# A change to a kernel

A Trainium2 kernel in raw Bass. Each change is traced through the code before it is run; then its result is given, and at the end why.

## The inputs

From the reference program:

~~~python
D_MODEL = 1024
BATCH = 1
SEQ = 256
DEPTH = 1
N_META = 16
CHUNK = 128
PAD = CHUNK - N_META
CONF_WIDTH = D_MODEL
CONF_KERNEL = 31
SSM_INNER = 2 * D_MODEL
SSM_HEAD_DIM = 64
SSM_HEADS = SSM_INNER // SSM_HEAD_DIM
SSM_GROUPS = 4
SSM_STATE = 128
SSM_CONV = 7
XBC_WIDTH = SSM_INNER + 2 * SSM_GROUPS * SSM_STATE
N_BRANCHES = 2
N_EXPERTS = 16
CAPACITY_FACTOR = 2
EXPERT_FF = 2 * D_MODEL
OFF_CONF = 0
OFF_Z = OFF_CONF + 2 * CONF_WIDTH
OFF_XBC = OFF_Z + SSM_INNER
OFF_DT = OFF_XBC + XBC_WIDTH
OFF_GATE = OFF_DT + 2 * SSM_HEADS
IN_WIDTH = OFF_GATE + N_BRANCHES * D_MODEL
EPS = 1e-6
GLA_HEADS = 4
GLA_DK = 64
GLA_DV = 128
GLA_GATE_RANK = 16
GLA_GATE_TEMP = 16.0
GLA_CHUNK = 64
SWA_HEADS = 8
SWA_KV_HEADS = 2
SWA_HEAD_DIM = 64
SWA_WINDOW = 128
SWA_BLOCK = 128
PEER_HEADS = 8
PEER_N_KEYS = 128
PEER_N_EXPERTS = PEER_N_KEYS * PEER_N_KEYS
PEER_QUERY_DIM = 256
PEER_TOPK = 16
PEER_TOKEN_BLOCK = 128
RMS_EPS = 1e-6
GLA_QK_WIDTH = GLA_HEADS * GLA_DK
def setup_inputs(seed=0):
    out = dict(first_inputs(seed))
    for name, value in second_inputs(seed + 1).items():
        if name != "x":
            out[name + "_2"] = value
    return out
def setup_inputs(seed=0):
    import zlib
    import numpy as np
    out = dict(_drawn_inputs(seed))
    spreads = {}
    factors = {'b_conf_dw': 3.736,
     'conf_ln_g': 6.147,
     'conf_ln_b': 6.094,
     'b_ssm_conv': 3.054,
     'ssm_d': 6.537,
     'w_ssm_norm': 4.605,
     'w_norm_ffn': 3.852,
     'norm1_g_2': 7.273,
     'norm2_g_2': 64.0,
     'b_gla_alpha_2': 8.0,
     'gla_norm_g_2': 24.645,
     'swa_sinks_2': 40.28,
     'swa_norm_g_2': 64.0,
     'final_g_2': 8.111}
    for name, (base, spread) in spreads.items():
        noise = np.random.default_rng([zlib.crc32(name.encode()), seed]).standard_normal(out[name].shape)
        drawn = base * np.exp(spread * noise) if base else spread * noise
        out[name] = __import__('jax').numpy.asarray(drawn.astype(out[name].dtype))
    for name, factor in factors.items():
        out[name] = (out[name] * factor).astype(out[name].dtype)
    return out
~~~

## The kernel

This version passes the check below. Parts that the changes do not touch are left out, as marked.

~~~python
from contextlib import ExitStack
import concourse.bass as bass
from concourse import mybir
P = 128
F32 = mybir.dt.float32
F32R = mybir.dt.float32r
U32 = mybir.dt.uint32
ACT = mybir.ActivationFunctionType
ALU = mybir.AluOpType
AX_X = mybir.AxisListType.X
D = 1024
KT = D // P
SEQ = 256
# ... lines 14 to 167 left out
def in_projection(nc, s):
    w = s.w
    BANKS = 4
# ... lines 171 to 204 left out
    with nc.Block() as block:
# ... lines 206 to 209 left out
        def _(pe):
            for i, (kind, m, unit, c) in enumerate(tiles):
                for at, ready, src, bank, done in ((SUM_AT, conf_done, s.conf, 4, summed), (VAR_AT, squared, squares, 5, var)):
                    if (kind, m) == at:
# ... lines 214 to 218 left out
                if i >= BANKS:
                    pe.wait_ge(evacuated, i - BANKS + 1)
                bank = s.ps[:, i % BANKS, :]
# ... lines 222 to 232 left out
        def _(act):
# ... lines 234 to 237 left out
            for i, (kind, m, unit, c) in enumerate(tiles):
# ... lines 239 to 251 left out
                src = s.ps[:, i % BANKS, 0:T]
                if kind == "a":
                    ins = act.activation(s.cpad[:, m, CONF_PAD:CONF_PAD + T], src, ACT.Copy)
# ... lines 255 to 258 left out
                elif kind == "x":
                    ins = act.activation(s.xpad[:, m, SSM_PAD:SSM_PAD + T], src, ACT.Copy)
# ... lines 261 to 266 left out
                else:
                    for j, (t0, n) in enumerate(TT):
                        ins = act.activation(s.dt_raw[0:n, j, :], s.ps[0:n, i % BANKS, j * 64:j * 64 + 64], ACT.Copy)
# ... lines 270 to 326 left out
SCANS = (FWD, BWD)
SCAN_COLS = [sum(n for _, n, _ in scan) for scan in SCANS]
DECAYS = 4
def ssd_prepare(nc, s):
# ... lines 331 to 353 left out
    with nc.Block() as block:
        @block.vector
        def _(dve):
# ... lines 357 to 365 left out
            for g in range(GROUPS):
                dve.wait_ge(cb, 3 * (g + 1))
                for j, (t0, n) in enumerate(TT):
                    for scan, mask, off in ((FWD, s.upto, 0), (BWD, s.since, SCAN_COLS[0])):
                        c0, width, at = scan[j]
                        last = dve.tensor_tensor(s.cb[0:n, g, off + at:off + at + width],
# ... lines 372 to 378 left out
        def _(act):
            for j, (t0, n) in enumerate(TT):
                for q in range(IT // 4):
                    i = 4 * j + q
                    act.wait_ge(xt, i + 1)
                    act.activation(s.x_tok[0:n, j, 512 * q:512 * q + 512], s.ps[0:n, 5 + i % 3, :], ACT.Copy)\
# ... lines 385 to 415 left out
def ssd_scan(nc, s):
# ... lines 417 to 451 left out
    with nc.Block() as block:
# ... lines 453 to 456 left out
        def _(pe):
# ... lines 458 to 465 left out
            for i in range(PASSES):
                h, d = i // 2, i % 2
                for r, at in enumerate(ADA_PASSES):
                    if i in at:
                        ada_products(pe, r, at.index(i))
# ... lines 471 to 478 left out
                for j, (t0, n) in enumerate(TT):
                    c0, width, at = SCANS[d][j]
                    last = pe.matmul(out[:, c0:c0 + width], xd(i)[0:n, j, :], s.decays[i % DECAYS][0:n, at:at + width],
# ... lines 482 to 487 left out
        def _(act):
            def scale_x(i):
# ... lines 490 to 492 left out
                for j, (t0, n) in enumerate(TT):
                    last = act.activation(xd(i)[0:n, j, :], s.x_tok[0:n, j, 64 * h:64 * h + 64], ACT.Copy,
# ... lines 495 to 498 left out
            for i in range(PASSES):
                h, d = i // 2, i % 2
                if i in (at.stop + 3 for at in ADA_PASSES):
                    r = i // 22
                    act.wait_ge(ada_done, r + 1)
                    for j in range(4):
                        act.activation(s.modrow[32 * j:32 * j + 1, r, :], s.ps[32 * j:32 * j + 1, 6 + r % 2, :],
                                       ACT.Copy).then_inc(ada_row, 1)
# ... lines 507 to 524 left out
        def _(dve):
# ... lines 526 to 531 left out
            def exponents(i):
# ... lines 533 to 536 left out
                for j, (t0, n) in enumerate(TT):
                    c0, width, at = SCANS[d][j]
                    dve.tensor_scalar(s.decays[i % DECAYS][0:n, at:at + width], s.ps[0:n, i % ROWS, c0:c0 + width],
# ... lines 540 to 554 left out
def project(nc, s, name, units, tiles, src, n, evacuate):
    BANKS = 8
# ... lines 557 to 560 left out
    with nc.Block() as block:
# ... lines 562 to 565 left out
        def _(pe):
            for i, (unit, c, width) in enumerate(tiles):
                wt = s.w.wait(pe, unit)
                if i >= BANKS:
                    pe.wait_ge(out, i - BANKS + 1)
                for k in range(kt):
                    last = pe.matmul(s.ps[0:width, i % BANKS, 0:n], wt[:, k, c:c + width], src[:, k, :],
# ... lines 573 to 575 left out
        def _(dve):
            for i, (_, _, width) in enumerate(tiles):
                dve.wait_ge(tiled, i + 1)
                evacuate(dve, i, s.ps[0:width, i % BANKS, 0:n]).then_inc(out, 1)
# ... lines 580 to 598 left out
def route(nc, s):
# ... lines 600 to 605 left out
    with nc.Block() as block:
# ... lines 607 to 611 left out
        def _(pe):
# ... lines 613 to 645 left out
            for half in range(2):
                for m in range(KT):
                    i = KT * half + m
                    if i >= 3:
                        pe.wait_ge(gathered_out, i - 2)
                    for j, (t0, n) in enumerate(TT):
                        for part in (s.tok_hi, s.tok_lo):
                            last = pe.matmul(s.ps[:, 5 + i % 3, 0:SLOTS // 2], part[0:n, j, P * m:P * m + P],
                                             s.onehot[0:n, j, SLOTS // 2 * half:SLOTS // 2 * (half + 1)],
# ... lines 655 to 657 left out
        def _(act):
            for j, (t0, n) in enumerate(TT):
                for q in range(2):
                    i = 2 * j + q
                    act.wait_ge(tok, i + 1)
                    act.activation(s.tok_hi[0:n, j, 512 * q:512 * q + 512], s.ps[0:n, 5 + i % 3, :], ACT.Copy)\
# ... lines 664 to 666 left out
            for half in range(2):
                for m in range(KT):
                    i = KT * half + m
                    act.wait_ge(gathered, i + 1)
                    act.activation(s.picked[:, m, SLOTS // 2 * half:SLOTS // 2 * (half + 1)],
                                   s.ps[:, 5 + i % 3, 0:SLOTS // 2], ACT.Copy).then_inc(gathered_out, 1)
            act.wait_ge(gathered_out, 2 * KT)
        @block.vector
        def _(dve):
# ... lines 676 to 697 left out
            for r in range(ROUNDS):
                at = slice(8 * r, 8 * r + 8)
                link(dve.max(s.top[:, at], s.work[:, :]))
                link(dve.max_index(s.top_at[:, at], s.top[:, at], s.work[:, :]))
                if r + 1 < ROUNDS:
                    link(dve.match_replace(s.work[:, :], s.top[:, at], s.work[:, :], -1.0))
# ... lines 704 to 710 left out
            for j in range(3):
                for half in range(2):
                    last = dve.tensor_scalar(s.onehot[:, j, SLOTS // 2 * half:SLOTS // 2 * (half + 1)],
                                             s.ps[:, 3 + half, 0:SLOTS // 2], s.row[:, j:j + 1], None, ALU.is_equal)
# ... lines 715 to 730 left out
def experts(nc, s):
# ... lines 732 to 743 left out
    with nc.Block() as block:
# ... lines 745 to 764 left out
        def _(pe):
            for sem in (products, turned, down, scattered):
                pe.sem_inc(sem, FIRST)
            with pe.Fori(0, EXPERTS) as e:
# ... lines 769 to 777 left out
                for c in range(2):
# ... lines 779 to 784 left out
                    for j in range(2):
                        wd = arrived(pe, e, 8 + 2 * c + j).rearrange("p (q n) -> p q n", q=4)
                        for q in range(4):
                            for half in range(2):
                                last = pe.matmul(s.ps[HALF * half:HALF * half + CAP, 5, :],
                                                 s.hidden_t[:, c, q, HALF * j:HALF * j + CAP],
                                                 wd[:, q, 512 * half:512 * half + 512],
# ... lines 792 to 801 left out
        def _(act):
            with act.Fori(0, EXPERTS) as e:
# ... lines 804 to 809 left out
                act.activation(s.y[:, :], s.ps[0:PAIR, 5, :], ACT.Copy).then_inc(y_out, 1)
# ... lines 811 to 837 left out
QT = SEQ // P
SWA_HEADS = 8
def by_tokens(nc, s):
# ... lines 841 to 844 left out
    with nc.Block() as block:
# ... lines 846 to 849 left out
        def _(pe):
# ... lines 851 to 855 left out
            for j in range(QT):
# ... lines 857 to 862 left out
        def _(act):
            for j in range(QT):
                act.wait_ge(done, 2 * j + 1)
                act.activation(s.v_gla[:, j, :], s.ps[:, 2 * j, :], ACT.Copy)
                act.wait_ge(done, 2 * j + 2)
                act.activation(s.v_swa[:, j, :], s.ps[:, 2 * j + 1, 0:P], ACT.Copy).then_inc(out, 1)
            act.activation(s.r_gla[:, :, :], s.r_gla[:, :, :], ACT.Silu)
            act.wait_ge(out, QT)
# ... lines 871 to 879 left out
def linear_attention(nc, s):
    cum, names = s.cum, ("refs", "q_in", "q_exp", "q_out", "k_in", "k_exp", "k_out", "scores", "masked", "o", "o_copied",
                         "squared", "summed", "std", "done")
    refs, q_in, q_exp, q_out, k_in, k_exp, k_out, scores, masked, o_done, o_out, squared, summed, std, done = (
        s.sem(f"gla_{k}") for k in names)
    tiles = [(b, j) for b in range(GLA_BLOCKS) for j in range(QT) if GLA_BLOCK * (b + 1) > P * j]
    with nc.Block() as block:
        @block.vector
        def _(dve):
# ... lines 889 to 918 left out
            for h in range(GLA_HEADS):
                dve.wait_ge(scores, h + 1)
                dve.tensor_tensor(s.sc_gla[:, h, :, :], s.ps[:, h, :].rearrange("p (j t) -> p j t", j=QT),
# ... lines 922 to 931 left out
        def _(pool):
            pool.memset(s.causal[:, :, :], 1.0).then_inc(done, 1)
            pool.wait_ge(done, 1)
            pool.affine_select(out=s.causal[:, :, :], in_=s.causal[:, :, :], compare_op=ALU.is_ge, fill=0.0,
                               base=0, pattern=[[-P, QT], [1, SEQ]], channel_multiplier=-1).then_inc(done, 1)
        @block.scalar
        def _(act):
# ... lines 939 to 943 left out
            for h in range(GLA_HEADS):
                act.wait_ge(o_done, h + 1)
                act.activation(s.sq_gla[:, SEQ * h:SEQ * h + SEQ], s.ps[:, 4 + h % 2, 0:SEQ], ACT.Square).then_inc(squared, 1)
                act.activation(s.cat[:, h, :], s.ps[:, 4 + h % 2, 0:SEQ], ACT.Copy).then_inc(o_out, 1)
# ... lines 948 to 951 left out
        def _(pe):
            pe.wait_ge(refs, 1)
            pe.wait_ge(q_out, 1)
            for h in range(GLA_HEADS):
# ... lines 956 to 964 left out
                last.then_inc(scores, 1)
            for h in range(GLA_HEADS):
# ... lines 967 to 969 left out
                for j in range(QT):
                    last = pe.matmul(s.ps[:, 4 + h % 2, 0:SEQ], s.v_gla[:, j, GLA_DV * h:GLA_DV * h + GLA_DV],
                                     s.sc_gla[:, h, j, :], start=j == 0, stop=j == QT - 1)
# ... lines 973 to 977 left out
def window_attention(nc, s):
    PARTS = ((0, P, P), (P, 2 * P, 0))
    names = ("consts", "far", "scores", "maxed", "exp", "normed", "turned", "copied", "o", "o_out", "shift")
    consts, far, scores, maxed, exped, normed, turned, copied, o_done, o_out, shift = (s.sem(f"swa_{k}") for k in names)
    W = 3 * P
    with nc.Block() as block:
# ... lines 984 to 989 left out
                               base=P, pattern=[[-1, 2 * P]], channel_multiplier=1).then_inc(consts, 1)
            pool.wait_ge(consts, 2)
            pool.affine_select(out=s.dist[:, :], in_=s.dist[:, :], compare_op=ALU.is_ge, fill=-NEG,
                               base=-1, pattern=[[1, 2 * P]], channel_multiplier=-1).then_inc(far, 1)
        @block.tensor
        def _(pe):
            for h in range(SWA_HEADS):
                r, m = 64 * (h // 4), h % 4
                pe.matmul(s.ps[:, h, 0:P], s.q_swa[r:r + 64, m, 0:P], s.k_swa[r:r + 64, 0:P], start=True, stop=True)
                pe.matmul(s.ps[:, h, P:W], s.q_swa[r:r + 64, m, P:SEQ], s.k_swa[r:r + 64, 0:SEQ],
                          start=True, stop=True).then_inc(scores, 1)
            def turn(h):
                pe.wait_ge(normed, h + 1)
                if h >= 2:
                    pe.wait_ge(copied, h - 1)
                for q in range(3):
                    last = pe.matmul(s.ps[:, h % 2, P * q:P * q + P], s.sc_swa[:, h, P * q:P * q + P], s.ident[:, :],
                                     is_transpose=True, start=True, stop=True)
                last.then_inc(turned, 1)
            turn(0)
            for h in range(SWA_HEADS):
                r, m = 64 * (h // 4), h % 4
                if h + 1 < SWA_HEADS:
                    turn(h + 1)
                pe.wait_ge(copied, h + 1)
                out, v = s.ps[r:r + 64, 4 + m, :], s.v_swa
                pe.matmul(out[:, 0:P], v[:, 0, r:r + 64], s.p_t[:, h % 2, 0:P], start=True, stop=True)
                pe.matmul(out[:, P:SEQ], v[:, 0, r:r + 64], s.p_t[:, h % 2, P:2 * P], start=True, stop=False)
                pe.matmul(out[:, P:SEQ], v[:, 1, r:r + 64], s.p_t[:, h % 2, 2 * P:W], start=False, stop=True)\
                  .then_inc(o_done, 1)
        @block.vector
        def _(dve):
            link = lambda ins: s.dve.link(dve, ins)
            dve.wait_ge(far, 1)
            for h in range(SWA_HEADS):
                dve.wait_ge(scores, h + 1)
                for c, n, c0 in PARTS:
                    last = dve.scalar_tensor_tensor(s.sc_swa[:, h, c:c + n], s.dist[:, c0:2 * P],
                                                    -(2.0 ** -(h + 1)), s.ps[:, h, c:c + n], ALU.mult, ALU.add)
            link(last)
            for q, (c, n, _) in enumerate(PARTS):
                last = dve.tensor_reduce(s.max_swa[:, q, :], s.sc_swa[:, :, c:c + n], AX_X, ALU.max)
            link(last)
            for q in range(2):
                last = dve.tensor_tensor(s.max_swa[:, q, :], s.max_swa[:, q, :], s.col("sinks"), ALU.max)
            link(last)
            for q in range(2):
                last = dve.tensor_tensor(s.sink[:, q, :], s.col("sinks"), s.max_swa[:, q, :], ALU.subtract)
            link(last)
            dve.tensor_scalar(s.max_swa[:, :, :], s.max_swa[:, :, :], -1.0, None, ALU.mult).then_inc(maxed, 1)
            dve.wait_ge(exped, 1)
            link(dve.tensor_tensor(s.sum_swa[:, :, :], s.sum_swa[:, :, :], s.sink[:, :, :], ALU.add))
            link(dve.reciprocal(s.sum_swa[:, :, :], s.sum_swa[:, :, :]))
            for h in range(SWA_HEADS):
                for q, (c, n, _) in enumerate(PARTS):
                    last = dve.tensor_scalar(s.sc_swa[:, h, c:c + n], s.sc_swa[:, h, c:c + n],
                                             s.sum_swa[:, q, h:h + 1], None, ALU.mult)
                last.then_inc(normed, 1)
            for m in range(4):
                dve.wait_ge(o_done, m + 5)
                last = dve.tensor_copy(s.cat[:, 4 + m, :], s.ps[:, 4 + m, 0:SEQ])
            link(last)
        @block.scalar
        def _(act):
            act.wait_ge(maxed, 1)
            act.activation(s.sink[:, :, :], s.sink[:, :, :], ACT.Exp)
            for h in range(SWA_HEADS):
                for q, (c, n, _) in enumerate(PARTS):
                    last = act.activation(s.sc_swa[:, h, c:c + n], s.sc_swa[:, h, c:c + n], ACT.Exp,
                                          bias=s.max_swa[:, q, h:h + 1], accum_out=s.sum_swa[:, q, h:h + 1])
            last.then_inc(exped, 1)
            for h in range(SWA_HEADS):
                act.wait_ge(turned, h + 1)
                if h >= 2:
                    act.wait_ge(o_done, h - 1)
                act.activation(s.p_t[:, h % 2, :], s.ps[:, h % 2, 0:W], ACT.Copy).then_inc(copied, 1)
KEYS = 128
PEER_HEADS = 8
TOPK = 16
LISTS = PEER_HEADS * TOPK
# ... lines 1070 to 1091 stand in the diff
                wt = w.wait(pe, u_q + m // 4)
                if m >= BANKS:
                    pe.wait_ge(query_out, m - BANKS + 1)
                for k in range(KT):
                    last = pe.matmul(s.ps[:, m % BANKS, 0:SEQ], wt[:, k, P * (m % 4):P * (m % 4) + P], s.m2[:, k, :],
                                     start=k == 0, stop=k == KT - 1)
                last.then_inc(query, 1)
                if m:
                    score(m - 1)
            score(QUERIES - 1)
            for b in range(BATCHES):
                pe.wait_ge(lists, b + 1)
                for j in range(QT):
                    for q in range(3):
                        last = pe.matmul(s.ps[HALF * b:HALF * b + HALF, j, P * q:P * q + P],
                                         s.lists[:, b, q, HALF * j:HALF * j + HALF], s.ident[:, :],
                                         start=True, stop=True)
# ... lines 1109 to 1131 stand in the diff
                rows = slice(HALF * b, HALF * b + HALF)
                for j in range(QT):
                    act.activation(s.lists_t[rows, :, P * j:P * j + P],
                                   s.ps[rows, j, 0:3 * P].rearrange("p (q t) -> p q t", q=3), ACT.Copy).then_inc(turned_out, 1)
            act.wait_ge(turned_out, BATCHES * QT)
        @block.vector
        def _(dve):
            link = link_of(dve)
            def top16(values, best, where):
                n = len(values)
                for i in range(n):
                    last = dve.max(best[i][:, 0:8], values[i])
                link(last)
                for i in range(n):
                    last = dve.max_index(where[i][:, 0:8], best[i][:, 0:8], values[i])
                link(last)
                for i in range(n):
                    last = dve.match_replace(values[i], best[i][:, 0:8], values[i], -3.0e38)
                link(last)
                for i in range(n):
                    last = dve.max(best[i][:, 8:16], values[i])
                link(last)
# ... lines 1154 to 1168 stand in the diff
                link(dve.tensor_tensor(s.cand[:, :, :, :], v1.unsqueeze(3).to_broadcast(shape),
                                       v2.unsqueeze(2).to_broadcast(shape), ALU.add))
                flat = s.cand[:, :, :, :].rearrange("p h a b -> p h (a b)")
                gate = s.lists[:, b, 2, :].rearrange("p (h k) -> p h k", h=PEER_HEADS)
                top16([flat[:, h, :] for h in range(PEER_HEADS)], [gate[:, h, :] for h in range(PEER_HEADS)],
                      [s.pair[:, h, :] for h in range(PEER_HEADS)])
                dve.tensor_scalar(s.half_i[:, 0, :, :], s.pair[:, :, :], 4, None, ALU.logical_shift_right)
                link(dve.tensor_scalar(s.half_i[:, 1, :, :], s.pair[:, :, :], TOPK - 1, None, ALU.bitwise_and))
                link(dve.tensor_copy(s.half_f[:, :, :, :], s.half_i[:, :, :, :]))
                link(dve.tensor_copy(s.first[:, :], gate[:, :, 0:1].rearrange("p h o -> p (h o)")))
                dve.tensor_tensor(gate, gate, s.first[:, :].unsqueeze(2).to_broadcast([P, PEER_HEADS, TOPK]), ALU.subtract)\
                   .then_inc(shifted, 1)
                for q in range(2):
                    hit = s.cand[:, :, :, :]
                    link(dve.tensor_tensor(hit.rearrange("p h k a -> p (h k) a"),
                                           s.half_f[:, q, :, :].rearrange("p h k -> p (h k)").unsqueeze(2).to_broadcast([P, LISTS, TOPK]),
                                           s.iota[:, 0:TOPK].unsqueeze(1).to_broadcast([P, LISTS, TOPK]), ALU.is_equal))
                    link(dve.tensor_tensor(hit, hit, s.place_f[:, PEER_HEADS * q:PEER_HEADS * (q + 1), :].unsqueeze(2)
                                           .to_broadcast(shape), ALU.mult))
                    link(dve.tensor_reduce(s.lists[:, b, q, :], hit.rearrange("p h k a -> p (h k) a"), AX_X, ALU.add))
                dve.wait_ge(exped, b + 1)
                link(dve.tensor_reduce(s.first[:, :], gate, AX_X, ALU.add))
                link(dve.reciprocal(s.first[:, :], s.first[:, :]))
                dve.tensor_tensor(gate, gate, s.first[:, :].unsqueeze(2).to_broadcast([P, PEER_HEADS, TOPK]), ALU.mult)\
                   .then_inc(lists, 1)
TOKENS = 4
BANKS_W = 4
BODY = BANKS_W * TOKENS
def peer_weights(nc, s):
    e1, e2, gate = (s.lists_t[:, q, :] for q in range(3))
    hot1, gated, hot2, product, out, m2_hi, m2_lo = (
        s.sem(f"weights_{k}") for k in ("hot1", "gated", "hot2", "product", "out", "m2_hi", "m2_lo"))
    shape = [P, TOKENS, KEYS]
    with nc.Block() as block:
        @block.sync
        def _(sp):
            for q in range(PEER_SLOTS):
                sp.dma_start(s.v_rows[:, q, :], s.d["peer_v"][:, q, :]).then_inc(s.v_in[q], 16)
            sp.wait_ge(m2_lo, 1)
            for q in range(PEER_SLOTS):
                sp.dma_start(s.u_rows[:, q, :], s.d["peer_u"][q]).then_inc(s.u_in[q], 16)
        @block.vector
        def _(dve):
            dve.wait_ge(m2_hi, 1)
            dve.tensor_tensor(s.m2_lo[:, :, :], s.m2, s.m2_hi[:, :, :].bitcast(F32), ALU.subtract).then_inc(m2_lo, 1)
            with dve.Fori(0, SEQ // BODY) as g:
                for b in range(BANKS_W):
                    dve.wait_ge(product, BANKS_W * g + b + 1)
                    at = bass.ds(g * BODY + b * TOKENS, TOKENS)
                    for hot, e, sem in ((s.hot1, e1, hot1), (s.hot2, e2, hot2)):
                        dve.tensor_tensor(hot[:, b, :, :], s.iota[:, 0:KEYS].unsqueeze(1).to_broadcast(shape),
                                          e[:, at].unsqueeze(2).to_broadcast(shape), ALU.is_equal).then_inc(sem, 1)
        @block.gpsimd
        def _(pool):
            with pool.Fori(0, SEQ // BODY) as g:
                for b in range(BANKS_W):
                    pool.wait_ge(hot1, BANKS_W * g + b + 1)
                    pool.tensor_tensor(s.hot1[:, b, :, :], s.hot1[:, b, :, :],
                                       gate[:, bass.ds(g * BODY + b * TOKENS, TOKENS)].unsqueeze(2).to_broadcast(shape),
                                       ALU.mult).then_inc(gated, 1)
        @block.tensor
        def _(pe):
            pe.sem_inc(product, BANKS_W)
            with pe.Fori(0, SEQ // BODY) as g:
                for b in range(BANKS_W):
                    pe.wait_ge(gated, BANKS_W * g + b + 1)
                    pe.wait_ge(hot2, BANKS_W * g + b + 1)
                    pe.wait_ge(out, BANKS_W * g + b + 1)
                    for t in range(TOKENS):
                        last = pe.matmul(s.ps[:, b, P * t:P * t + P], s.hot1[:, b, t, :], s.hot2[:, b, t, :],
                                         start=True, stop=True)
                    last.then_inc(product, 1)
        @block.scalar
        def _(act):
            act.activation(s.m2_hi[:, :, :], s.m2, ACT.Copy).then_inc(m2_hi, 1)
            act.sem_inc(out, BANKS_W)
            with act.Fori(0, SEQ // BODY) as g:
                for b in range(BANKS_W):
                    act.wait_ge(product, BANKS_W * g + b + 1 + BANKS_W)
                    act.activation(s.weight[:, bass.ds(g * BODY + b * TOKENS, TOKENS), :],
                                   s.ps[:, b, :].rearrange("p (t e) -> p t e", t=TOKENS), ACT.Copy).then_inc(out, 1)
# ... lines 1250 to 1252 left out
def peer_experts(nc, s):
# ... lines 1254 to 1270 left out
    def v_products(pe, g, q, stop=False):
# ... lines 1272 to 1274 left out
        for a, v, sem in ((s.act_hi, s.v_hi, act_lo), (s.act_lo, s.v_hi, v_lo), (s.act_hi, s.v_lo, None)):
            for j in range(QT):
                for half in range(2):
                    last = pe.matmul(s.ps[:, 4 + 2 * j + half, :], a[:, q % 2, P * j:P * j + P],
                                     v[:, 512 * half:512 * half + 512], start=False, stop=stop and sem is None,
# ... lines 1280 to 1283 left out
    def upper_u(act, g, q):
        arrived(act, s.u_in, g, q)
        act.activation(s.u_hi[:, :], s.u_rows[:, q % PEER_SLOTS, :], ACT.Copy).then_inc(u_hi, 1)
# ... lines 1287 to 1290 left out
    with nc.Block() as block:
# ... lines 1292 to 1321 left out
        def _(act):
            def key(g, q, last=False):
# ... lines 1324 to 1329 left out
                act.activation(s.act_hi[:, q % 2, :], s.act2[:, q % 2, :], ACT.Copy).then_inc(act_hi, 1)
                arrived(act, s.v_in, g, q)
                act.wait_ge(used, i + FIRST)
                act.activation(s.v_hi[:, :], s.v_rows[:, q % PEER_SLOTS, :], ACT.Copy).then_inc(v_hi, 1)
# ... lines 1334 to 1340 left out
            for bank in range(4):
                act.activation(s.y2[:, bank // 2, 512 * (bank % 2):512 * (bank % 2) + 512], s.ps[:, 4 + bank, :],
                               ACT.Copy).then_inc(y_out, 1)
# ... lines 1344 to 1367 left out
def peer_residual(nc, s):
    turned, added = s.sem("resid_turned"), s.sem("resid_added")
    with nc.Block() as block:
        @block.tensor
        def _(pe):
            for k in range(KT):
                for j in range(QT):
# ... lines 1375 to 1384 left out
def second_block(nc, s, opener, first_part):
    mod = lambda i: s.mod[:, KT * i:KT * i + KT]
    u0 = s.in2_first
    with ExitStack() as stage:
# ... lines 1389 to 1391 left out
        s.v_gla, s.v_swa = sb("v_gla", [P, QT, 512]), sb("v_swa", [P, QT, P])
# ... lines 1393 to 1407 left out
        with ExitStack() as inner:
            sb = opener(inner)
            s.ref, s.keys = sb("ref", [P, 2 * GLA_BLOCKS]), sb("keys", [P, 2, KEPT[-1]])
            s.sc_gla, s.causal = sb("sc_gla", [P, GLA_HEADS, QT, SEQ]), sb("causal", [P, QT, SEQ])
# ... lines 1412 to 1423 left out
    with ExitStack() as stage:
        sb = opener(stage)
        s.q_peer, s.peer_keys = sb("q_peer", [P, 2 * PEER_HEADS, SEQ]), sb("peer_keys", [P, 2, KEYS])
        s.keys_in = start_load(nc, s, "keys", s.peer_keys[:, :, :], s.d["peer_keys"].rearrange("a d n -> d a n"))
        s.peer_s = sb("peer_s", [P, QT, 2 * PEER_HEADS, KEYS])
        s.best, s.place = (sb(k, [P, QT, 2 * PEER_HEADS, TOPK], dt) for k, dt in (("best", F32), ("place", U32)))
        s.place_f, s.cand = sb("place_f", [P, 2 * PEER_HEADS, TOPK]), sb("cand", [P, PEER_HEADS, TOPK, TOPK])
        s.pair, s.half_i = sb("pair", [P, PEER_HEADS, TOPK], U32), sb("half_i", [P, 2, PEER_HEADS, TOPK], U32)
        s.half_f, s.first = sb("half_f", [P, 2, PEER_HEADS, TOPK]), sb("first", [P, PEER_HEADS])
        s.lists = sb("lists", [P, QT, 3, LISTS])
        peer_lists(nc, s)
    first_part.close()
    with ExitStack() as stage:
# ... lines 1437 to 1441 left out
        s.y2 = flat[:, 0:QT * D].rearrange("p (j n) -> p j n", j=QT)
# ... lines 1443 to 1456 left out
def build_program(nc, d, out):
    s = Core()
    s.nc, s.d, s.out = nc, d, out
    with ExitStack() as whole:
# ... lines 1461 to 1463 left out
        s.sem = lambda name: whole.enter_context(nc.semaphore(name))
        s.ps = whole.enter_context(nc.psum_tensor("ps", [P, 8, 512], F32))
# ... lines 1466 to 1485 left out
        with ExitStack() as mixer:
# ... lines 1487 to 1497 left out
            with ExitStack() as stage:
# ... lines 1499 to 1506 left out
                flat, at = s.u[:, :, :].rearrange("p k t -> p (k t)"), 0
                cut = {}
                for k, n in (("dt", 192), ("a", 192), ("neg_cs", 192), ("a_exp", 64), ("csT", T), ("xd", 4 * 192), ("c_act", KT)):
                    cut[k], at = flat[:, at:at + n], at + n
# ... lines 1511 to 1593 left out
def layout(x):
# ... lines 1595 to 1629 left out
    arrays["peer_keys"] = np.stack([np.asarray(x["peer_keys_1_2"])[0].T, np.asarray(x["peer_keys_2_2"])[0].T])
# ... lines 1631 to 1642 left out
~~~

## The check

Each version is built for the chip and then run in the instruction-level simulator with its race detector on. The run must end, and the outputs must be finite and agree with the reference within bounds. A version can fail by a data race, a semaphore race, a deadlock, NaN or inf, wrong values, a read of memory that it has not written, or a refusal by the build. The simulator fills memory that was never written with NaN and refuses most reads of bytes that still belong to an earlier tile.

## Change 1, to the kernel above

~~~diff
--- before.py
+++ after.py
@@ -1070,22 +1070,24 @@
 def peer_lists(nc, s):
     link_of = lambda dve: (lambda ins: s.dve.link(dve, ins))
     w, u_q = s.w, s.in2_first + 7
-    BANKS, GROUP, BATCHES = 4, 4, 2
+    BANKS, BATCHES = 4, 2
     QUERIES = 2 * PEER_HEADS
     names = ("query", "query_out", "scores", "scores_out", "shifted", "exp", "lists", "turned", "turned_out")
     query, query_out, scores, scores_out, shifted, exped, lists, turned, turned_out = (s.sem(f"peer_{k}") for k in names)
+    def scores_at(h, j):
+        return s.ps[:, 4 + h % 4, 2 * P * j:2 * P * j + 2 * P]
     with nc.Block() as block:
         @block.tensor
         def _(pe):
             def score(m):
-                g, half = m // GROUP, m % 2
+                h, half = m // 2, m % 2
                 pe.wait_ge(query_out, m + 1)
-                if g >= 2:
-                    pe.wait_ge(scores_out, QT * (g - 1))
+                if h >= 4:
+                    pe.wait_ge(scores_out, QT * (h - 3))
                 for j in range(QT):
-                    last = pe.matmul(s.ps[:, 4 + 2 * (g % 2) + j, P * (m % GROUP):P * (m % GROUP) + P],
-                                     s.q_peer[:, m, P * j:P * j + P], s.peer_keys[:, half, :], start=True, stop=True)
-                if m % GROUP == GROUP - 1:
+                    last = pe.matmul(scores_at(h, j)[:, P * half:P * half + P], s.q_peer[:, m, P * j:P * j + P],
+                                     s.peer_keys[:, half, :], start=True, stop=True)
+                if half:
                     last.then_inc(scores, 1)
             pe.wait_ge(s.keys_in, 16)
             for m in range(QUERIES):
@@ -1109,23 +1111,22 @@
                 last.then_inc(turned, 1)
         @block.scalar
         def _(act):
-            def scores_of(g):
-                act.wait_ge(scores, g + 1)
+            def scores_of(h):
+                act.wait_ge(scores, h + 1)
                 for j in range(QT):
-                    act.activation(s.peer_s[:, j, :, :].rearrange("p (a h) n -> p h a n", a=2)[:, 2 * g:2 * g + 2],
-                                   s.ps[:, 4 + 2 * (g % 2) + j, :].rearrange("p (h a n) -> p h a n", h=2, a=2),
-                                   ACT.Copy).then_inc(scores_out, 1)
+                    act.activation(s.peer_s[:, j, :, :].rearrange("p (a h) n -> p h a n", a=2)[:, h],
+                                   scores_at(h, j).rearrange("p (a n) -> p a n", a=2), ACT.Copy).then_inc(scores_out, 1)
             def exp_of(b):
                 act.wait_ge(shifted, b + 1)
                 act.activation(s.lists[:, b, 2, :], s.lists[:, b, 2, :], ACT.Exp).then_inc(exped, 1)
             for m in range(QUERIES):
                 act.wait_ge(query, m + 1)
                 act.activation(s.q_peer[:, m, :], s.ps[:, m % BANKS, 0:SEQ], ACT.Copy).then_inc(query_out, 1)
-                if m % GROUP == 0 and m:
-                    scores_of(m // GROUP - 1)
+                if m % 2 == 0 and m:
+                    scores_of(m // 2 - 1)
                 if m == QUERIES - 2:
                     exp_of(0)
-            scores_of(QUERIES // GROUP - 1)
+            scores_of(PEER_HEADS - 1)
             exp_of(1)
             for b in range(BATCHES):
                 act.wait_ge(turned, b + 1)
@@ -1154,15 +1155,15 @@
                 for i in range(n):
                     last = dve.max_index(where[i][:, 8:16], best[i][:, 8:16], values[i])
                 link(last)
-            def best_of(g):
-                dve.wait_ge(scores_out, QT * (g + 1))
-                at = [(j, half, h) for j in range(QT) for half in range(2) for h in (0, 1)]
-                where = [PEER_HEADS * half + 4 * j + 2 * (g % 2) + h for j, half, h in at]
-                top16([s.peer_s[:, j, PEER_HEADS * half + 2 * g + h, :] for j, half, h in at],
-                      [s.best[:, g // 2, i, :] for i in where], [s.place[:, g // 2, i, :] for i in where])
+            def best_of(h):
+                dve.wait_ge(scores_out, QT * (h + 1))
+                at = [(j, half) for j in range(QT) for half in range(2)]
+                where = [PEER_HEADS * half + 4 * j + h % 4 for j, half in at]
+                top16([s.peer_s[:, j, PEER_HEADS * half + h, :] for j, half in at],
+                      [s.best[:, h // 4, i, :] for i in where], [s.place[:, h // 4, i, :] for i in where])
             for b in range(BATCHES):
-                best_of(2 * b)
-                best_of(2 * b + 1)
+                for h in range(4 * b, 4 * b + 4):
+                    best_of(h)
                 shape = [P, PEER_HEADS, TOPK, TOPK]
                 v1, v2 = s.best[:, b, 0:PEER_HEADS, :], s.best[:, b, PEER_HEADS:2 * PEER_HEADS, :]
                 dve.tensor_copy(s.place_f[:, :, :], s.place[:, b, :, :])
~~~

### Trace

1. The hunks in order.
 - Constants: `GROUP` goes, and `scores_at(h, j)` is added. It names PSUM bank 4 + h%4, columns 256j to 256j+255.
 - `score(m)`: the unit changes from four queries (two heads) to two queries (one head). The wait becomes `scores_out >= QT*(h-3)` for h >= 4, and `scores` rises once per head.
 - `scores_of(h)`: one head is copied from PSUM to `peer_s`, with two increments of `scores_out`.
 - The scalar loop calls `scores_of(m // 2 - 1)` at even m above 0, then `scores_of(PEER_HEADS - 1)`.
 - `best_of(h)`: four lists at a time instead of eight, with destinations in `best` and `place`.
 - The batch loop calls `best_of` for heads 4b to 4b+3.

2. Bank layout. `s.ps` is [P, 8, 512] F32, so a bank holds 512 columns. For h=0, `scores_at(0,0)` is bank 4 columns 0:256 and `scores_at(0,1)` is bank 4 columns 256:512. Query 2h+half goes to columns 256j + 128*half, 128 wide. The four blocks start at 0, 128, 256 and 384, so they are disjoint and end at 512. For h=7 the bank is 7. No block crosses a bank.

3. Do the four `start=True` matmuls in one bank damage each other? The Trainium skill's PSUM page says that the flag clears written bits over the bank and quadrants, not data, and that harm comes when a cleared group later accumulates. Each block here is one matmul with `start=True, stop=True`. Nothing accumulates later, so the earlier blocks keep their data.

4. Does the consumer start only after both queries and both token tiles? `if half: last.then_inc(scores, 1)` fires on j=1 of the odd query. For h=0 the writes are score(0) with j=0,1 and score(1) with j=0,1, and the last one carries the increment. The TensorE page states that matmuls start and complete in program order, so `act.wait_ge(scores, h + 1)` covers all four blocks. Only the tensor queue increments `scores`.

5. Bank reuse, first trip at h=4. score(8) writes bank 4 and waits for `scores_out >= 2*(4-3) = 2`. `scores_of(0)` makes exactly two increments, one for each j, both from the scalar queue. Could value 2 come from anything else? The increments follow h order on one strict FIFO queue, each attached to its activation. So 2 means that both reads of bank 4 are done.
 - h=5 waits for 4 and reuses bank 5, whose reads by h=1 gave 3 and 4.
 - h=7 waits for 8 and reuses bank 7, whose reads by h=3 gave 7 and 8.
 - score(9), the odd query of h=4, repeats the wait for 2, which still holds.

6. PSUM collision between tensor writes and scalar reads. The two j halves now share a bank, so a copy of j=0 during a write of j=1 would collide even at disjoint columns. Step 4 closes that: the copy waits until all four writes are complete. The next writes to the bank are those of h+4, which step 5 orders behind both copies. Other concurrent work uses `s.ps[:, m % BANKS, 0:SEQ]`, banks 0 to 3, and scores stay in 4 to 7.

7. Query operands. `pe.wait_ge(query_out, m + 1)` precedes the read of `s.q_peer[:, m, ...]`, and `query_out` reaches m+1 only after that copy. `peer_keys` is covered by `pe.wait_ge(s.keys_in, 16)`.

8. Can the two queues block each other? Tensor order is query m, then score(m-1).
 - m=2: the tensor engine produces query 2 (`query` = 3) and score(1), which needs `query_out >= 2`. The scalar queue has by then copied 0 and 1. It then copies 2 and runs `scores_of(0)`, which needs `scores >= 1`, from score(1). No cycle.
 - m=9: query 9 needs `query_out >= 6`. score(8) needs `query_out >= 9` and `scores_out >= 2`. The scalar queue reaches 9 at m=8 before calling `scores_of(3)`, which needs `scores >= 4` from score(7), issued before query 9.
 - m=14: query 14 needs `query_out >= 11`, then score(13) needs `query_out >= 14` and `scores_out >= 6`. Both are met by scalar work at m <= 13; `scores_of(5)` at m=12 has already brought the latter to 12. The scalar queue then passes `scores_of(6)`, which needs 7, given by score(13).
 - m=15: query 15 needs `query_out >= 12`. score(14) needs `query_out >= 15` and `scores_out >= 8`. The scalar copy of query 15 gives 16, which score(15) needs. That brings `scores` to 8 for `scores_of(7)`.

9. Does `exp_of(0)` at m=14 cause a block with the vector queue? It waits for `shifted >= 1`. The vector queue needs `scores_out >= 8` through `best_of(3)`, and `scores_of(3)` was issued at m=8. No vector wait before `shifted` needs scalar work at or after m=14. `dve.wait_ge(exped, b + 1)` comes after `shifted`. In batch 1 `best_of(7)` needs 16, given by `scores_of(7)` before `exp_of(1)`. The final `pe.wait_ge(lists, b + 1)` is behind score(15), and the vector queue waits on no tensor work beyond the scores.

10. Copy shapes. `peer_s[:, j, :, :]` is [P, 16, 128]. The rearrange gives [P, 8, 2, 128], and `[:, h]` gives [P, 2, 128] at rows h and 8+h. The source [P, 256] becomes [P, 2, 128], with a as the outer 128-column block. So a=0 holds query 2h and a=1 query 2h+1. `peer_keys[:, half, :]` matches that half. Both are F32, with partitions in dim 0. The integer index has a counterpart in `flat[:, h, :]`, and a missing trailing index appeared in the old `[:, 2 * g:2 * g + 2]`.

11. Which rows does `best_of(h)` read? `peer_s[:, j, 8*half + h, :]` for j and half in {0,1}. `scores_of(h)` wrote h and 8+h for both j. The wait for 2(h+1) is its last increment: 2 for h=0, 8 for h=3, 16 for h=7. `match_replace` rewrites only those rows while the scalar engine writes rows of other heads, so nothing overlaps.

12. Destination rows. `where` = 8*half + 4j + h%4, in batch h//4. For h=0: 0, 4, 8, 12. For h=3: 3, 7, 11, 15. The four heads of a batch fill 0 to 15 exactly once. The old formula for head 2g+h' gave 4j + 2(g%2) + h' = 4j + head%4 in batch g//2, the same map. So `v1`, `v2` and `place_f` read fully written rows in the former order, and the transposition downstream sees the same layout.

13. Ordering inside `top16` with n=4. Each phase ends in `link(last)` before the next reads what it wrote, the final `max_index` included. Does linking only the last of four leave an earlier one open? The skill makes the vector queue strict FIFO, so the last one's completion stands for the phase. The final link precedes `tensor_copy(s.place_f...)`. The body of `link` is left out; the change only calls it more often, 20 extra times.

14. Leftover names. No printed line of `peer_lists` after the edit uses `GROUP`, and `QUERIES`, `BATCHES` and `BANKS` remain. `scores_at` is defined before both blocks that call it. No buffer grows.

15. Weighing. The riskiest new access is the scalar copy of the j=0 half from a bank that also takes the j=1 writes, with that bank reused four heads later. The increment on the last matmul of the odd query closes the first side and `pe.wait_ge(scores_out, QT * (h - 3))` the second. Counts, layouts and queue order all agree, so the forecast is a pass. What remains is small: the indexing form and the extra links.

Verdict before the run: it passes the check (chance of passing: 94 in 100).

### Result

The version passed the check.

## Why change 1 passed

A near version failed with a data race:

~~~text
PsumBankConflict: PSUM bank conflict (core 0): PE WRITE(ps) and the earlier Activation READ(ps) both use PSUM bank 4, partitions 0-31, and nothing orders them: the earlier instruction is Activation instruction #623 and engine PE is only synchronized with Activation instructions through #622.
Prior Instruction I-6903 : ACT Activation wait:S[peer_scores]>=1 out=[dt.float32@peer_s_set:[[4096, 128], [1024, 2], [1, 128]]] in=[dt.float32@ps_set+2048:[[4096, 128], [1, 256]], 0, 1, 0] func=ActivationFunctionType.Copy  update:S[peer_scores_out]++1
[cut]
~~~

From that version to this one:

~~~diff
--- before.py
+++ after.py
@@ -1076,5 +1076,5 @@
     query, query_out, scores, scores_out, shifted, exped, lists, turned, turned_out = (s.sem(f"peer_{k}") for k in names)
     def scores_at(h, j):
-        return s.ps[:, 4 + 2 * (h // 2 % 2) + j, 2 * P * (h % 2):2 * P * (h % 2) + 2 * P]
+        return s.ps[:, 4 + h % 4, 2 * P * j:2 * P * j + 2 * P]
     with nc.Block() as block:
         @block.tensor
~~~

The place that could break most easily is a scalar copy of one head's scores while the tensor engine writes the next head's. The Trainium skill's PSUM page gives the rule: TensorE and ScalarE must not be in one bank and quadrant at once, even at disjoint columns.

With `s.ps[:, 4 + h % 4, 2 * P * j:2 * P * j + 2 * P]` each head owns a bank for four heads. `scores` rises only after its four matmuls. The next writer is head h+4, held by `pe.wait_ge(scores_out, QT * (h - 3))`: 2 for head 4, both copies of head 0.

The near version used `4 + 2 * (h // 2 % 2) + j`, so heads 0 and 1 shared banks 4 and 5. Its message shows the copy waiting for `peer_scores` >= 1 and reading 256 columns at `ps_set+2048`, which is 4 × 512: bank 4, head 0, j=0. The PE write is not identified by instruction; likely it is score(2), head 1. That write waits only for `query_out >= 3`, since `h >= 4` is false. Likely #622 is the copy of query 2 and #623 the copy of scores that follows it, which fits "only synchronized ... through #622". On a chip the PSUM page predicts a collision for the near version wherever the two accesses overlap in time; not run.

The trace in hindsight. Steps 4, 5 and 6 decided it: all four blocks complete before the copy, head 4 waits for 2 and head 7 for 8, and no other head's score writes enter the bank meanwhile. Recounted: `scores_of(5)` at m=12 brings `scores_out` to 12, and four more `top16` calls of five links give 20. Step 13 rests on the left-out body of `link` and step 10 partly on the indexing form; the simulator run settles both for the check. It settles nothing about the chip, where bank separation rests on the semaphores and the PSUM page.

To carry over. When a change makes the PSUM handoff unit smaller, check that no bank and quadrant holds both a unit being read and one that may be written, because disjoint columns do not help. Then check that the reuse wait counts every copy of the bank's previous owner.
